# Attention layer: later start for the first compression stage, slot credits for its scratch tiles, and a separate buffer for its raw input

A Trainium2 kernel in Tile, reviewed for correctness before it was run.

## The reference

~~~python
import jax, jax.numpy as jnp
from jax import lax
import numpy as np
D_MODEL = 1024
BATCH = 1
SEQ = 256
DEPTH = 2
HEAD_DIM = 64
ROPE_THETA = 10000.0
EPS = 1e-6
NEG = -1e30
TINY = 1e-30
FORCE_SCORE = 1e9
DIL_PAIRS = ((128, 1), (512, 4), (2048, 16))
N_DIL = 3
A_HEADS_PER_GROUP = 8
A_HEADS = N_DIL * A_HEADS_PER_GROUP
A_BLOCK = 128
A_OUT = A_HEADS_PER_GROUP * HEAD_DIM
B_Q_HEADS = 8
B_KV_HEADS = 2
B_GQA = B_Q_HEADS // B_KV_HEADS
CMP_LEN = 32
CMP_STRIDE = 16
CMP_HIDDEN = 256
SEL_LEN = 64
N_SELECT = 16
WIN = 512
B_BLOCK = 128
B_OUT = B_Q_HEADS * HEAD_DIM
D_FF = 2816
CONV_W = 3
A_QKV = 3 * A_HEADS * HEAD_DIM
B_QD = B_Q_HEADS * HEAD_DIM
B_KV = 3 * 2 * B_KV_HEADS * HEAD_DIM
B_GATE = 3 * B_Q_HEADS
MERGE = 2 * D_MODEL
N_IN = A_QKV + B_QD + B_KV + B_GATE + MERGE
IN_SPLITS = (A_QKV, A_QKV + B_QD, A_QKV + B_QD + B_KV, A_QKV + B_QD + B_KV + B_GATE)
kernel_name = 'hybrid_dilated_nsa_convffn'
def rmsnorm(x, g):
    xf = x.astype(jnp.float32)
    y = xf * lax.rsqrt(jnp.mean(xf * xf, axis=-1, keepdims=True) + EPS)
    return (y * g.astype(jnp.float32)).astype(x.dtype)
def rope_tables(pos):
    half = HEAD_DIM // 2
    inv_freq = ROPE_THETA ** (-jnp.arange(half, dtype=jnp.float32) / half)
    ang = pos.astype(jnp.float32)[:, None] * inv_freq[None, :]
    return jnp.cos(ang), jnp.sin(ang)
def apply_rope(x, cos, sin):
    half = HEAD_DIM // 2
    shape = (cos.shape[0],) + (1,) * (x.ndim - 3) + (half,)
    c = cos.reshape(shape).astype(x.dtype)
    s = sin.reshape(shape).astype(x.dtype)
    x1, x2 = x[..., :half], x[..., half:]
    return jnp.concatenate([x1 * c - x2 * s, x2 * c + x1 * s], axis=-1)
def banded_attention(q, k, v, max_dist, block):
    n, L, hk, g, dh = q.shape
    nb = L // block
    n_prev = -(-max_dist // block)
    qb = q.reshape(n, nb, block, hk, g, dh)
    def band(t):
        tb = t.reshape(n, nb, block, hk, dh)
        tp = jnp.pad(tb, ((0, 0), (n_prev, 0), (0, 0), (0, 0), (0, 0)))
        return jnp.concatenate([tp[:, i:i + nb] for i in range(n_prev + 1)], axis=2)
    kb, vb = band(k), band(v)
    s = jnp.einsum('nbqhgd,nbkhd->nbhgqk', qb, kb, preferred_element_type=jnp.float32) * (dh ** -0.5)
    qpos = jnp.arange(nb)[:, None] * block + jnp.arange(block)[None, :]
    kpos = (jnp.arange(nb)[:, None] - n_prev) * block + jnp.arange((n_prev + 1) * block)[None, :]
    dist = qpos[:, :, None] - kpos[:, None, :]
    valid = (dist >= 0) & (dist <= max_dist) & (kpos[:, None, :] >= 0)
    s = jnp.where(valid[None, :, None, None], s, NEG)
    lse = jax.nn.logsumexp(s, axis=-1)
    p = jnp.exp(s - lse[..., None])
    o = jnp.einsum('nbhgqk,nbkhd->nbqhgd', p.astype(v.dtype), vb)
    return o.reshape(n, L, hk, g, dh), lse.transpose(0, 1, 4, 2, 3).reshape(n, L, hk, g)
def dilated_mixer(q, k, v):
    B, S, _, dh = q.shape
    hpg = A_HEADS_PER_GROUP
    outs, lses = [], []
    for gi, (window, dil) in enumerate(DIL_PAIRS):
        hs = slice(gi * hpg, (gi + 1) * hpg)
        L = S // dil
        Lp = -(-L // A_BLOCK) * A_BLOCK
        def to_sub(t):
            t = t.reshape(B, L, dil, hpg, dh).transpose(0, 2, 1, 3, 4).reshape(B * dil, L, hpg, dh)
            return jnp.pad(t, ((0, 0), (0, Lp - L), (0, 0), (0, 0)))
        o, lse = banded_attention(to_sub(q[:, :, hs])[:, :, :, None], to_sub(k[:, :, hs]),
                                  to_sub(v[:, :, hs]), window // dil, A_BLOCK)
        o = o[:, :L, :, 0].reshape(B, dil, L, hpg, dh).transpose(0, 2, 1, 3, 4).reshape(B, S, hpg, dh)
        lse = lse[:, :L, :, 0].reshape(B, dil, L, hpg).transpose(0, 2, 1, 3).reshape(B, S, hpg)
        outs.append(o)
        lses.append(lse)
    wts = jax.nn.softmax(jnp.stack(lses, axis=0), axis=0)
    o = jnp.sum(wts[..., None] * jnp.stack(outs, axis=0).astype(jnp.float32), axis=0)
    return o.astype(q.dtype).reshape(B, S, A_OUT)
def compress(t, pos_emb, w1, w2):
    B, S, H, dh = t.shape
    r = CMP_LEN // CMP_STRIDE
    nc = S // CMP_STRIDE
    n_cmp = nc - r + 1
    ch = t.reshape(B, nc, CMP_STRIDE, H, dh)
    blk = jnp.concatenate([ch[:, i:i + n_cmp] for i in range(r)], axis=2)
    blk = blk + pos_emb[None, None, :, None, :].astype(t.dtype)
    flat = blk.transpose(0, 1, 3, 2, 4).reshape(B, n_cmp, H, CMP_LEN * dh)
    return jax.nn.gelu(flat @ w1) @ w2
def nsa_mixer(q, k_cmp, v_cmp, k_sel, v_sel, k_win, v_win, gate_logits):
    B, S, H, G, dh = q.shape
    scale = dh ** -0.5
    n_cmp = k_cmp.shape[1]
    n_slc = S // SEL_LEN
    n_sel = min(N_SELECT, n_slc)
    r = CMP_LEN // CMP_STRIDE
    nq = S // B_BLOCK
    cmp_end = jnp.arange(n_cmp) * CMP_STRIDE + CMP_LEN - 1
    blk_ids = jnp.arange(n_slc)
    kb_sel = k_sel.reshape(B, n_slc, SEL_LEN, H, dh).transpose(0, 3, 1, 2, 4)
    vb_sel = v_sel.reshape(B, n_slc, SEL_LEN, H, dh).transpose(0, 3, 1, 2, 4)
    b_idx = jnp.arange(B)[:, None, None, None]
    h_idx = jnp.arange(H)[None, None, :, None]
    q_blocks = q.reshape(B, nq, B_BLOCK, H, G, dh).transpose(1, 0, 2, 3, 4, 5)
    def step(args):
        qb, bi = args
        t = bi * B_BLOCK + jnp.arange(B_BLOCK)
        s = jnp.einsum('bqhgd,bchd->bqhgc', qb, k_cmp, preferred_element_type=jnp.float32) * scale
        valid = (cmp_end[None, :] <= t[:, None])[None, :, None, None, :]
        s_m = jnp.where(valid, s, NEG)
        m = jnp.max(s_m, axis=-1, keepdims=True)
        e = jnp.where(valid, jnp.exp(s_m - m), 0.0)
        p = e / jnp.maximum(jnp.sum(e, axis=-1, keepdims=True), TINY)
        o_cmp = jnp.einsum('bqhgc,bchd->bqhgd', p.astype(v_cmp.dtype), v_cmp)
        imp = jnp.sum(p, axis=3)
        chunk = sum(jnp.pad(imp, ((0, 0), (0, 0), (0, 0), (i, r - 1 - i))) for i in range(r))
        p_slc = chunk.reshape(B, B_BLOCK, H, n_slc, SEL_LEN // CMP_STRIDE).sum(-1)
        cur = t // SEL_LEN
        forced = (blk_ids[None] == 0) | (blk_ids[None] == cur[:, None]) | (blk_ids[None] == cur[:, None] - 1)
        causal_blk = blk_ids[None] * SEL_LEN <= t[:, None]
        score = jnp.where(forced[None, :, None], FORCE_SCORE,
                          jnp.where(causal_blk[None, :, None], p_slc, -1.0))
        _, sel = lax.top_k(score, n_sel)
        kg = kb_sel[b_idx, h_idx, sel].reshape(B, B_BLOCK, H, n_sel * SEL_LEN, dh)
        vg = vb_sel[b_idx, h_idx, sel].reshape(B, B_BLOCK, H, n_sel * SEL_LEN, dh)
        kpos = (sel[..., None] * SEL_LEN + jnp.arange(SEL_LEN)).reshape(B, B_BLOCK, H, n_sel * SEL_LEN)
        s2 = jnp.einsum('bqhgd,bqhkd->bqhgk', qb, kg, preferred_element_type=jnp.float32) * scale
        s2 = jnp.where((kpos <= t[None, :, None, None])[:, :, :, None, :], s2, NEG)
        p2 = jax.nn.softmax(s2, axis=-1)
        o_sel = jnp.einsum('bqhgk,bqhkd->bqhgd', p2.astype(vg.dtype), vg)
        return o_cmp, o_sel
    o_cmp, o_sel = lax.map(step, (q_blocks, jnp.arange(nq)))
    o_cmp = o_cmp.transpose(1, 0, 2, 3, 4, 5).reshape(B, S, H, G, dh)
    o_sel = o_sel.transpose(1, 0, 2, 3, 4, 5).reshape(B, S, H, G, dh)
    o_win, _ = banded_attention(q, k_win, v_win, WIN - 1, B_BLOCK)
    g = jax.nn.sigmoid(gate_logits.reshape(B, S, 3, H, G, 1))
    o = g[:, :, 0] * o_cmp + g[:, :, 1] * o_sel + g[:, :, 2] * o_win
    return o.reshape(B, S, B_OUT)
def causal_dwconv(t, w, b):
    S = t.shape[1]
    tp = jnp.pad(t, ((0, 0), (CONV_W - 1, 0), (0, 0)))
    out = b
    for i in range(CONV_W):
        out = out + w[i] * tp[:, i:i + S]
    return out
def setup_inputs(seed: int = 0) -> dict:
    key = jax.random.key(seed)
    ks = jax.random.split(key, 18)
    def nrm(k, shape, fan):
        return jax.random.normal(k, shape, jnp.float32) * fan ** -0.5
    def gain(k, shape):
        return 1.0 + 0.01 * jax.random.normal(k, shape, jnp.float32)
    return {
        'x': jax.random.normal(ks[0], (BATCH, SEQ, D_MODEL), jnp.float32),
        'norm_mix_g': gain(ks[1], (DEPTH, D_MODEL)),
        'w_in': nrm(ks[2], (DEPTH, D_MODEL, N_IN), D_MODEL),
        'a_q_g': gain(ks[3], (DEPTH, HEAD_DIM)),
        'a_k_g': gain(ks[4], (DEPTH, HEAD_DIM)),
        'b_q_g': gain(ks[5], (DEPTH, HEAD_DIM)),
        'b_k_g': gain(ks[6], (DEPTH, 3, HEAD_DIM)),
        'cmp_pos': 0.02 * jax.random.normal(ks[7], (DEPTH, 2, CMP_LEN, HEAD_DIM), jnp.float32),
        'cmp_w1': nrm(ks[8], (DEPTH, 2, CMP_LEN * HEAD_DIM, CMP_HIDDEN), CMP_LEN * HEAD_DIM),
        'cmp_w2': nrm(ks[9], (DEPTH, 2, CMP_HIDDEN, HEAD_DIM), CMP_HIDDEN),
        'w_proj_a': nrm(ks[10], (DEPTH, A_OUT, D_MODEL), A_OUT),
        'w_proj_b': nrm(ks[11], (DEPTH, B_OUT, D_MODEL), B_OUT),
        'w_out': nrm(ks[12], (DEPTH, D_MODEL, D_MODEL), D_MODEL),
        'norm_ffn_g': gain(ks[13], (DEPTH, D_MODEL)),
        'w_up': nrm(ks[14], (DEPTH, D_MODEL, 2 * D_FF), D_MODEL),
        'conv_w': nrm(ks[15], (DEPTH, CONV_W, D_FF), CONV_W),
        'conv_b': 0.01 * jax.random.normal(ks[16], (DEPTH, D_FF), jnp.float32),
        'w_down': nrm(ks[17], (DEPTH, D_FF, D_MODEL), D_FF),
    }
def reference(x, norm_mix_g, w_in, a_q_g, a_k_g, b_q_g, b_k_g, cmp_pos, cmp_w1, cmp_w2,
              w_proj_a, w_proj_b, w_out, norm_ffn_g, w_up, conv_w, conv_b, w_down):
    B, S, _ = x.shape
    cos, sin = rope_tables(jnp.arange(S))
    n_cmp = S // CMP_STRIDE - CMP_LEN // CMP_STRIDE + 1
    cos_c, sin_c = rope_tables(jnp.arange(n_cmp) * CMP_STRIDE + CMP_LEN - 1)
    for l in range(DEPTH):
        h = rmsnorm(x, norm_mix_g[l])
        proj = h @ w_in[l]
        a_qkv, b_q, b_kv, b_gate, merge = jnp.split(proj, IN_SPLITS, axis=-1)
        a_qkv = a_qkv.reshape(B, S, 3, A_HEADS, HEAD_DIM)
        qa = apply_rope(rmsnorm(a_qkv[:, :, 0], a_q_g[l]), cos, sin)
        ka = apply_rope(rmsnorm(a_qkv[:, :, 1], a_k_g[l]), cos, sin)
        out_a = dilated_mixer(qa, ka, a_qkv[:, :, 2])
        qb = apply_rope(rmsnorm(b_q.reshape(B, S, B_KV_HEADS, B_GQA, HEAD_DIM), b_q_g[l]), cos, sin)
        b_kv = b_kv.reshape(B, S, 3, 2, B_KV_HEADS, HEAD_DIM)
        k_cmp = compress(b_kv[:, :, 0, 0], cmp_pos[l, 0], cmp_w1[l, 0], cmp_w2[l, 0])
        k_cmp = apply_rope(rmsnorm(k_cmp, b_k_g[l, 0]), cos_c, sin_c)
        v_cmp = compress(b_kv[:, :, 0, 1], cmp_pos[l, 1], cmp_w1[l, 1], cmp_w2[l, 1])
        k_sel = apply_rope(rmsnorm(b_kv[:, :, 1, 0], b_k_g[l, 1]), cos, sin)
        k_win = apply_rope(rmsnorm(b_kv[:, :, 2, 0], b_k_g[l, 2]), cos, sin)
        out_b = nsa_mixer(qb, k_cmp, v_cmp, k_sel, b_kv[:, :, 1, 1], k_win, b_kv[:, :, 2, 1], b_gate)
        gate = jax.nn.sigmoid(merge.reshape(B, S, 2, D_MODEL))
        mixed = gate[:, :, 0] * (out_a @ w_proj_a[l]) + gate[:, :, 1] * (out_b @ w_proj_b[l])
        x = x + mixed @ w_out[l]
        h = rmsnorm(x, norm_ffn_g[l])
        g_in, u = jnp.split(h @ w_up[l], 2, axis=-1)
        x = x + (jax.nn.silu(causal_dwconv(g_in, conv_w[l], conv_b[l])) * u) @ w_down[l]
    return x
_drawn_inputs = setup_inputs
def setup_inputs(seed=0):
    import zlib
    import numpy as np
    out = dict(_drawn_inputs(seed))
    spreads = {}
    factors = {'norm_mix_g': 8.0,
     'a_q_g': 8.0,
     'a_k_g': 8.0,
     'b_q_g': 8.0,
     'b_k_g': 8.0,
     'cmp_pos': 8.0,
     'norm_ffn_g': 5.255,
     'conv_b': 7.788}
    for name, (base, spread) in spreads.items():
        noise = np.random.default_rng([zlib.crc32(name.encode()), seed]).standard_normal(out[name].shape)
        drawn = base * np.exp(spread * noise) if base else spread * noise
        out[name] = __import__('jax').numpy.asarray(drawn.astype(out[name].dtype))
    for name, factor in factors.items():
        out[name] = (out[name] * factor).astype(out[name].dtype)
    return out
~~~

## The kernel before

This version passed the check below.

Parts that the change does not touch are left out, as marked.

~~~python
from collections import deque
from contextlib import ExitStack
import numpy as np
import concourse.bass as bass
import concourse.tile as tile
from concourse import mybir
from concourse._compat import with_exitstack
from concourse.masks import make_identity
F32 = mybir.dt.float32
F32R = mybir.dt.float32r
BF16 = mybir.dt.bfloat16
AF = mybir.ActivationFunctionType
ALU = mybir.AluOpType
AX = mybir.AxisListType
PSUM = bass.MemoryType.PSUM
P = 128
D = 1024
S = 256
DEPTH = 2
DFF = 2816
NFT = DFF // P
EPS = 1e-6
NEG = -1e30
TINY = 1e-30
C_GELU = 0.7978845608028654
UW = 2048
A_SEGS = [(kind, hp, g) for hp in range(4) for kind in "qkv" for g in range(3)]
MERGE_AT = (1, 2, 3, 5)
W1_AT = (5, 6, 8, 10)
ORDER = np.concatenate(
    [np.arange(32) * 4 + r for r in (0, 1, 2, 3)] + [P + np.arange(32) * 4 + r for r in (3, 2, 1, 0)])
HALF = (np.concatenate([ORDER[0:64], ORDER[192:256]]), np.concatenate([ORDER[128:192], ORDER[64:128]]))
# ... lines 33 to 52 left out
N_UNITS = len(layer_units())
FFN_AT = [u[0] for u in layer_units()].index("up")
# ... lines 55 to 92 left out
def shape_tables():
# ... lines 94 to 102 left out
    ropec = np.stack([np.tile(cc, (8, 1)), np.tile(sc, (8, 1))], 1)
# ... lines 104 to 134 left out
def block_kernel(ctx, tc, xo_in, ws, g_norm, g_rope, pos, w2, conv, rope_c, ropec_c, mask_c, misc_c, out):
    nc = tc.nc
    V, A, G, T = nc.vector, nc.scalar, nc.gpsimd, nc.tensor
    com = ctx.enter_context(tc.tile_pool(name="com", bufs=1))
    acc_p = ctx.enter_context(tc.tile_pool(name="acc", bufs=3, space=PSUM))
    att_p = ctx.enter_context(tc.tile_pool(name="att", bufs=5, space=PSUM))
    def acc():
        t = acc_p.tile([P, 512], F32, name="acc")
        return t
    def att():
        t = att_p.tile([P, 512], F32, name="att")
        return t
    x = com.tile([P, 9, S], F32, name="x")
    warm = com.tile([P, 32], F32, name="warm")
    G.memset(warm, 0.0)
    gain = com.tile([P, 2 * DEPTH, 8], F32, name="gain")
    ones = com.tile([P, P], F32, name="ones")
    G.memset(ones, 1.0)
    ident = com.tile([P, P], F32, name="ident")
# ... lines 154 to 157 left out
    perm = com.tile([P, 2, P], F32, name="perm")
    masks = com.tile([P, 1152], F32, name="masks")
    misc = com.tile([P, 96], F32, name="misc")
    ropec = com.tile([P, 2, 64], F32, name="ropec")
    cossin = com.tile([P, 2, 2, 64], F32, name="cossin")
# ... lines 163 to 175 left out
    def after(i, j):
        tc.add_manual_dep(i.ins if hasattr(i, "ins") else i, (j.ins if hasattr(j, "ins") else j).name,
                          mybir.DependencyInfo(mybir.DependencyClass.NoSync, mybir.DependencyReason.DATA), reason="order")
    def load_half(i, c0, w):
        raw = com.tile([P, UW // 2], F32, name="raw", bufs=5)
# ... lines 181 to 185 left out
    def prepare(upto):
        while nxt[0] < len(units) and nxt[0] <= upto:
# ... lines 188 to 198 left out
            if u[:3] == ("in", "c11", 1):
                hi, lo = [attn_pool[0].tile([P, UW], F32R, name=n, tag=tag, bufs=1) for n, tag in
                          (("hi1", "bigA"), ("lo1", "bigT"))]
            else:
                hi = pool.tile([P, UW], F32R, name="hi", bufs=nb)
                lo = pool.tile([P, UW], F32R, name="lo", bufs=nb)
            step = w // 4 if (i, w // 4) in early else w // 2
            for c0 in range(0, w, step):
# ... lines 207 to 211 left out
                def halve(i=i, h=hi[:, c], l=lo[:, c], r=raw):
# ... lines 213 to 217 left out
                    if i == 3:
                        after(diff, gate["fin"])
                pend.append((i, halve))
            split[i] = (hi, lo)
            nxt[0] += 1
# ... lines 223 to 226 left out
    def next_unit(ahead=2):
# ... lines 228 to 234 left out
        return split.pop(i)
    side = deque()
    active = []
    chains = []
# ... lines 239 to 243 left out
    def start(g):
        chains.append(g)
        advance(chains, g)
    def tick(depth=5):
# ... lines 248 to 251 left out
        for g in list(active):
            advance(active, g)
        if side and len(active) < depth:
            active.append(side.popleft())
            advance(active, active[-1])
    def drain():
        while side or active or chains:
            tick()
    def mm3(o, a_hi, a_lo, b_hi, b_lo, first, last):
# ... lines 261 to 267 left out
    def new_u(pool=com, name="hT"):
        u = pool.tile([P, 2, 8, S], F32R, name=name)
        sums.clear()
        return u
    def feed(u, m, gi, permute, src=None):
# ... lines 273 to 287 left out
        if m == 0:
            sums["acc"] = com.tile([P, S], F32, name="acc2", bufs=1)
        sq = sums["acc"] if m == 0 else com.tile([P, S], F32, name="sq", bufs=2)
# ... lines 291 to 296 left out
        fin = com.tile([P, S], F32, name="fin", bufs=1)
# ... lines 298 to 305 left out
    def first_squares(src):
        for m in range(0, 8, 2):
            sq = com.tile([P, 2, S], F32, name="sq2", bufs=4)
# ... lines 309 to 313 left out
        sums["fin"] = com.tile([P, S], F32, name="fin", bufs=1)
        gate["fin"] = V.tensor_add(sums["fin"], sq[:, 0], sq[:, 1])
    def rstd_col(late=False):
# ... lines 317 to 319 left out
        r = com.tile([P, 4, 2], F32, name="rstd", bufs=2)
# ... lines 321 to 326 left out
    def diagonal(r):
        sums["dg"] = com.tile([P, S], F32, name="dg", bufs=1)
        for t in range(2):
            A.activation(sums["dg"][:, t * P:(t + 1) * P], ident, AF.Copy, scale=r[:, 2, t:t + 1])
    def rstd_row(r=None):
# ... lines 332 to 335 left out
        rb = com.tile([P, S], F32, name="rb", bufs=1)
        A.copy(rb, ps[:, 0:S])
        return rb
    def run(mms, hooks={}):
        for i, f in enumerate(mms):
            if i in hooks:
                hooks[i]()
            f()
    def feat_major(o, hi, lo, src, ms, nk):
        todo = []
        for k in range(nk):
            todo += [(o, hi[:, k, ms], src[:, 0, k], k == 0, False), (o, hi[:, k, ms], src[:, 1, k], False, False),
                     (o, lo[:, k, ms], src[:, 0, k], False, k == nk - 1)]
        return [lambda a=a: T.matmul(a[0], a[1], a[2], start=a[3], stop=a[4]) for a in todo]
    def attention_layer(l, pool, hT):
        def rsqrt8(o, ss, n, up):
            V.tensor_scalar(ss, ss, up / 64.0, up * EPS, op0=ALU.mult, op1=ALU.add)
            gate["pow"] = G.tensor_tensor(o, ss, mhalf[:, :n], op=ALU.pow)
        qS = pool.tile([P, 2, 4, S], F32R, name="qS")
        tabs = pool.tile([P, 2, 2, 5, 64], F32, name="tabs")
        gr = pool.tile([P, 2, 6, 64], F32, name="gr", tag="pt", bufs=4)
        post = pool.tile([P, 2, 16], F32, name="post")
        w2t = pool.tile([P, 2, 2, 64], F32, name="w2t")
        def rope_loads(queue):
            if l == 0:
                load = queue.dma_start(cossin, rope_c.rearrange("p (a t d) -> p a t d", a=2, t=2))
                after(load, copies[1])
            load = queue.dma_start(gr, bass.AP(tensor=g_rope.tensor, offset=g_rope.offset + l * 768, ap=[[0, P], [1, 768]])
                                   .rearrange("p (a k d) -> p a k d", a=2, k=6))
            if l == 0:
                after(load, copies[1])
        def other_loads():
            nc.sync.dma_start(post, pos[l].rearrange("p (a j) -> p a j", a=2))
            nc.sync.dma_start(w2t, w2[l].rearrange("p (a b d) -> p a b d", a=2, b=2))
            if l == 0:
                nc.sync.dma_start(ropec, ropec_c.rearrange("p (a d) -> p a d", a=2))
                nc.sync.dma_start(misc[:, 0:72], misc_c)
        def table(k0, k1):
            for a in range(2):
                i = G.tensor_tensor(tabs[:, a, :, k0:k1], cossin[:, a, :, None, :].to_broadcast([P, 2, k1 - k0, 64]),
                                    gr[:, a, None, k0:k1, :].to_broadcast([P, 2, k1 - k0, 64]), op=ALU.mult)
                if l == 0 and k0 < 3:
                    after(i, gate["pow"])
        if l:
            rope_loads(nc.sync)
            other_loads()
            table(3, 5)
        tabc = pool.tile([P, 2, 64], F32, name="tabc")
        qscA = pool.tile([P, 2, 4, 3, 2], F32, name="qscA")
        qscH = pool.tile([P, 2, 4, 2, 2], F32, name="qscH")
        qscB = pool.tile([P, 2, 8], F32, name="qscB")
        bigF = pool.tile([P, 2, 16, 2, 16], F32, name="F", tag="bigF", bufs=1)
        def big(n, tag):
            t = pool.tile([P, 2, 4, S], F32R, name=n, tag=tag, bufs=1)
            return t
        gs = pool.tile([P, 2, 3, 8], F32, name="gs")
        kS = pool.tile([P, 2, 4, S], F32R, name="kS")
        vB = pool.tile([P, 2, 2, P], F32, name="vB")
        kraw = pool.tile([P, 2, 2, P], F32, name="kraw", tag="qraw", bufs=4)
        craw = pool.tile([P, 2, 4, 64], F32, name="craw", tag="pt", bufs=4)
        oT = {}
        qkT, vA = {}, {}
        nrm = {}
        def scaled(dst, src, t, r=slice(0, P)):
            return A.activation(dst, src, AF.Copy, scale=nrm["col"][r, 2, t:t + 1])
        ready = {"b": 0, "o": 0, "t": 0, 0: 0, 1: 0, 2: 0, 3: 0}
        def rope_run(raw, kind, t, nh, ksc, fin, pre=None):
            t1 = pool.tile([P, 8, 64], F32, name="t1", bufs=4)[:, :nh]
            A.activation(t1, raw, AF.Square)
            yield
            ss = pool.tile([P, 2, 8], F32, name="rss", bufs=4)
            V.tensor_reduce(ss[:, 0, :nh], t1, axis=AX.X, op=ALU.add)
            rk = ss[:, 1, :nh] if ksc is None else ksc
            rsqrt8(rk, ss[:, 0, :nh], nh, 1.0 if ksc is None else 64.0)
            yield
            for _ in range(3 if ksc is None else 0):
                yield
            if ksc is None:
                V.tensor_tensor(raw, raw, rk[:, :, None].to_broadcast([P, nh, 64]), op=ALU.mult)
            t2 = pool.tile([P, 8, 64], F32, name="t2", bufs=1)[:, :nh]
            V.tensor_tensor(t1, raw, tabs[:, 0, t, kind, None, :].to_broadcast([P, nh, 64]), op=ALU.mult)
            V.tensor_tensor(t2.rearrange("p h (u d) -> p h u d", u=2), swap_halves(raw),
                            tabs[:, 1, t, kind].rearrange("p (u d) -> p u d", u=2)[:, None].to_broadcast([P, nh, 2, 32]),
                            op=ALU.mult)
            V.tensor_add(t1, t1, t2)
            if pre:
                pre(t1)
            yield
            yield
            fin(t1)
        def chunk_in(c, ncols, post_fn):
            ps = [acc(), acc()]
            un = {}
            def unit(kh):
                un[kh] = [z[:, :4 * ncols].rearrange("p (k n) -> p k n", k=4)
                          for z in next_unit(1 if c == "c10" and kh == 1 else 2)]
            def mms(kh, t, ks, first, last):
                for k in ks:
                    tok = slice(t * P, (t + 1) * P)
                    mm3(ps[t][:, :ncols], hT[:, 0, kh * 4 + k, tok], hT[:, 1, kh * 4 + k, tok], un[kh][0][:, k],
                        un[kh][1][:, k], first and k == ks[0], last and k == ks[-1])
            if c == "c11":
                unit(0)
                if l == 0:
                    G.tensor_copy(tabs[:, :, 0, :, 0:1], nrm["col"][:, 2:4, None, 0:1].to_broadcast([P, 2, 5, 1]))
                    table(3, 5)
                for t in range(2):
                    for kh in range(2):
                        if t == 0 and kh == 1:
                            unit(1)
                        mms(kh, t, range(4), kh == 0, kh == 1)
                        if kh == 1:
                            post_fn(t, ps[t])
                        tick()
                return
            for kh in range(2):
                unit(kh)
                if c == "c10" and kh == 1 and l == 0:
                    first_squares(x[:, 1:9])
# ... lines 455 to 472 left out
        def post_c10(t, ps):
            scaled(craw[:, t], ps[:, 0:256].rearrange("p (a d) -> p a d", d=64), t)
            scaled(kraw[:, t, 0], ps[:, 256:384], t)
            gate[4 + l * N_UNITS] = scaled(vB[:, t, 0], ps[:, 384:512], t)
# ... lines 477 to 484 left out
        def rope_b(b, t):
            box = {}
            def pre(r):
                box["rd"] = pool.tile([P, 2, 2, 64], F32, name="rd", bufs=2)
# ... lines 489 to 499 left out
        def post_bq(t, ps):
            raw = pool.tile([P, 8, 64], F32, name="qraw", bufs=4)
# ... lines 502 to 515 left out
        def post_a(c):
            segs = A_SEGS[4 * c:4 * c + 4]
            runs = []
            for i, (kind, hp, g) in enumerate(segs):
                if runs and runs[-1][0] == kind and runs[-1][1] == hp:
                    runs[-1][4] += 1
                else:
                    runs.append([kind, hp, g, i, 1])
            def post(t, ps):
                tok = slice(t * P, (t + 1) * P)
                raw = None
                for kind, hp, g, i, n in runs:
                    src = ps[:, i * P:(i + n) * P]
                    gs_ = list(range(g, g + n))
                    if kind == "v":
                        if hp not in vA:
                            vA[hp] = pool.tile([P, 2, 3, P], F32, name="vA", bufs=2)
# ... lines 533 to 541 left out
                    if (kind, hp) not in qkT:
                        qkT[kind, hp] = pool.tile([P, 3, S], F32, name="qkT", bufs=4)
                    dst = qkT[kind, hp]
                    raw = pool.tile([P, 8, 64], F32, name="qraw", bufs=4)
# ... lines 546 to 576 left out
        def transposed(pt, b0, b1):
            p2 = att()
            for i in range(b0, b1):
                T.transpose(p2[:, (i - b0) * P:(i - b0 + 1) * P], pt[:, i * P:(i + 1) * P], ident)
            n = b1 - b0
            e = pool.tile([P, 4, P], F32, name="pT", bufs=5)
            A.copy(e[:, 0:n], p2[:, :n * P].rearrange("p (a q) -> p a q", a=n))
            return e
        free = {"pt": 4, "pT": 5}
        def take(tag, n):
            while free[tag] < n:
                yield
            free[tag] -= n
        def give(tag, n):
            free[tag] += n
        def job_a(hp):
# ... lines 593 to 595 left out
            mx = pool.tile([P, 2, 7], F32, name="mx", bufs=2)
            nb = pool.tile([P, 2, 4], F32, name="nb", bufs=2)
            ds = pool.tile([P, 2, 4], F32, name="ds", bufs=2)
            dr = pool.tile([P, 2, 4], F32, name="dr", bufs=2)
            rows = [slice(0, 64), slice(64, P)]
            lo, up = rows
            yield from take("pt", 2)
            pts = []
            def maxes(src, a, c, o, w, scale, m):
# ... lines 605 to 623 left out
            def max_seq(s0):
                for a in range(2):
                    pt = pool.tile([P, 896], F32, name="pt", bufs=4)
                    pts.append(pt)
                    maxes(s0[a], a, 0, 0, P, qscA[:, 0, hp, 0, a:a + 1], 0)
                    maxes(s0[a], a, P, P, S, qscA[:, 1, hp, 0, a:a + 1], 3)
# ... lines 630 to 661 left out
            yield
            yield from take("pT", 2)
            e = [transposed(pts[a], 0, 4) for a in range(2)]
            yield
# ... lines 666 to 676 left out
            col_pair(o, [(lambda z: z[:, 0:S], vh(0, 0), [e[h][:, 0:2].rearrange("p a q -> p (a q)") for h in range(2)]),
                         (lambda z: z[:, P:S], vh(1, 0), [e[h][:, 2] for h in range(2)]),
                         (halved(0), vh(0, 1), half_p(3, 0))], True, False)
            give("pT", 2)
            yield from take("pT", 2)
            e = [transposed(pts[a], 4, 7) for a in range(2)]
            give("pt", 2)
            yield
            col_pair(o, [(halved(0), vh(0, 2), half_p(0, 0)), (halved(1), vh(1, 1), half_p(1, 1)),
                         (halved(1), vh(1, 2), half_p(2, 1))], False, True)
            give("pT", 2)
            yield
            split_evac(oT["a"][:, 0, hp], oT["a"][:, 1, hp], o[:, 0:S])
# ... lines 690 to 694 left out
        def job_b(hp, t):
# ... lines 696 to 701 left out
            mx = pool.tile([P, 2, 4], F32, name="mxb", bufs=4)
            d = pool.tile([P, 2, 2, 2], F32, name="db", bufs=6)
            e = []
            def qk(a):
                s = att()
                for i in range(2):
                    T.matmul(s[:, :2 * nk].rearrange("p (b k) -> p b k", b=2), qS[:, a, hp, tok], kS[:, i, kv:4:2, 0:nk],
                             start=i == 0, stop=i == 1)
                return s
            def softmax(a, s):
                pt = pool.tile([P, 896], F32, name="pt", bufs=4)
                for b in range(2):
                    V.tensor_tensor_reduce(out=pt[:, b * nk:(b + 1) * nk], in0=s[:, b * nk:(b + 1) * nk],
                                           in1=masks[:, 896 * t:896 * t + nk],
                                           scale=qscB[:, t, 2 * hp + a:2 * hp + a + 1],
                                           scalar=-3e38, op0=ALU.add, op1=ALU.max, accum_out=mx[:, a, b:b + 1])
                V.tensor_scalar(mx[:, a, 2:4], mx[:, a, 0:2], -1.0, None, op0=ALU.mult)
                for b in range(2):
                    A.activation(pt[:, b * nk:(b + 1) * nk], pt[:, b * nk:(b + 1) * nk], AF.Exp,
                                 bias=mx[:, a, 2 + b:3 + b], accum_out=d[:, 0, b, a:a + 1])
                return pt
            def normalize(a, pt):
                V.reciprocal(d[:, 1, :, a], d[:, 0, :, a])
                V.tensor_tensor(d[:, 1, :, a], d[:, 1, :, a], gs[:, t, 1:3, 2 * hp + a], op=ALU.mult)
                for b in range(2):
                    V.tensor_scalar(pt[:, b * nk:(b + 1) * nk], pt[:, b * nk:(b + 1) * nk], d[:, 1, b, a:a + 1], None,
                                    op0=ALU.mult)
            yield from take("pt", 1)
            s0 = qk(0)
            yield
            p0 = softmax(0, s0)
            s1 = qk(1)
            yield
            normalize(0, p0)
            p1 = softmax(1, s1)
            yield
            yield from take("pT", 2)
            e.append(transposed(p0, 0, 2 * (t + 1)))
            normalize(1, p1)
            yield
            e.append(transposed(p1, 0, 2 * (t + 1)))
            give("pt", 1)
            yield
            o = att()
            col_pair(o, [(lambda z: z[:, 0:P], lambda h, b=b, kt=kt: vB[:, kt, b, kv * 64:(kv + 1) * 64],
                          [e[h][:, b * (t + 1) + kt] for h in range(2)]) for b in range(2) for kt in range(t + 1)], True, True)
            give("pT", 2)
            yield
            V.tensor_copy(ob_all()[:, hp, tok], o[:, 0:P])
            ready["o"] += 1
        def ob_all():
            if "ob" not in hps:
                hps["ob"] = pool.tile([P, 4, S], F32, name="ob_all")
            return hps["ob"]
        Fc = {}
        hps = {}
        pad = pool.tile([P, 16], F32, name="pad")
        G.memset(pad, 0.0)
        def job_cmp1():
            for kv in range(2):
                dup = pool.tile([P, 2, 2, 2, 64], F32, name="cdup", tag="pT", bufs=5)
                for h in range(2):
                    V.tensor_copy(dup[:, h], craw[:, :, 2 * kv + h, None, :].to_broadcast([P, 2, 2, 64]))
                yield
                ps = att()
                for h in range(2):
                    for t in range(2):
                        T.transpose(ps[:, (2 * h + t) * P:(2 * h + t + 1) * P],
                                    dup[:, h, t].rearrange("p a d -> p (a d)"), perm[:, t])
                T2 = pool.tile([P, 2, 264], F32, name="T2", tag="pt", bufs=4)
                for u in range(2):
                    r = slice(64 * u, 64 * u + 64)
                    A.copy(T2[r, :, 1 - u:1 - u + S], ps[r].rearrange("p (h q) -> p h q", h=2))
                if kv == 0:
                    hps["F"] = bigF
                Fv = hps["F"][:, kv]
                G.memset(Fv[:, :, :, 15:16], 0.0)
                for h in range(2):
                    tv = T2[:, h, 1:1 + S].rearrange("p (c j u) -> p u j c", j=8, u=2)
                    for jh in range(2):
                        V.tensor_tensor(Fv[:, 8 * jh:8 * jh + 8, h, 0:15], tv[:, 0, :, jh:15 + jh],
                                        post[:, kv, 8 * jh:8 * jh + 8, None].to_broadcast([P, 8, 15]), op=ALU.add)
                Fc[kv] = Fv
                yield
        def w1_unit(w):
            while len(Fc) < 2:
                tick()
            if w == 0:
                hps["ps"] = att()
            ps = hps["ps"]
            for jp, half in enumerate(next_unit()):
                wv = half.rearrange("p (u v n) -> p u v n", u=2, v=2)
                for kv in range(2):
                    for u in range(2):
                        r = 64 * kv + 32 * u
                        jj = 4 * w + 2 * jp + u
                        T.matmul(ps[r:r + 32, 0:256], hps["F"][:, kv, jj].rearrange("p h c -> p (h c)"), wv[:, u, kv],
                                 start=jj < 2, stop=jj >= 14)
            if w < 3:
                return
            hid = pool.tile([P, 256], F32, name="hid", bufs=1)
            A.copy(hid, ps[:, 0:256])
            hps["hid"] = hid
            side.appendleft(job_cmp2())
        def job_cmp2():
            while ready["b"] < 6:
                yield
            ps = att()
            for i in range(2):
                T.transpose(ps[:, i * P:(i + 1) * P], hps["hid"][:, i * P:(i + 1) * P], ident)
            yield from take("pT", 2)
            gl = pool.tile([P, 4, P], F32, name="gl", tag="pT", bufs=5)
            x4 = gl[:, 0:2].rearrange("p a q -> p (a q)").rearrange("p (b w c) -> p b w c", b=4, w=2)
            A.copy(gl[:, 0:2], ps[:, :256].rearrange("p (a q) -> p a q", a=2))
            xg, hg = gl[:, 2], gl[:, 3]
            V.tensor_add(xg.rearrange("p (b c) -> p b c", b=4), x4[:, :, 0], x4[:, :, 1])
            V.tensor_tensor(hg, xg, xg, op=ALU.mult)
            V.tensor_scalar(hg, hg, 0.044715, 1.0, op0=ALU.mult, op1=ALU.add)
            V.tensor_tensor(hg, hg, xg, op=ALU.mult)
            A.activation(hg, hg, AF.Tanh, scale=C_GELU)
            yield
            V.scalar_tensor_tensor(xg, hg, 1.0, xg, op0=ALU.add, op1=ALU.mult)
            hr = pool.tile([P, 4, P], F32, name="hr", tag="pT", bufs=5)
            V.tensor_scalar(hr.rearrange("p b (h g c) -> p (b h) g c", h=2, g=4),
                            xg.rearrange("p (b c) -> p b c", c=16)[:, :, None, :].to_broadcast([P, 8, 4, 16]),
                            0.5, None, op0=ALU.mult)
            yield
            give("pT", 2)
            cs = pool.tile([P, 4, P], F32, name="cs", tag="vA", bufs=2)
            ps = att()
            for kv in range(2):
                for hh in range(2):
                    T.matmul(ps[:, kv * 64:(kv + 1) * 64], hr[:, 2 * hh + kv], w2t[:, kv, hh], start=hh == 0, stop=hh == 1)
            kc = cs[:, 2].rearrange("p (a d) -> p a d", a=2)
            A.copy(kc, ps[:, :P].rearrange("p (a d) -> p a d", a=2))
            ss = pool.tile([P, 2], F32, name="css")
            t1 = cs[:, 3].rearrange("p (a d) -> p a d", a=2)
            A.activation(t1[:, 0], kc[:, 0], AF.Square, accum_out=ss[:, 0:1])
            rsqrt8(ss[:, 1:2], ss[:, 0:1], 1, 1.0)
            V.tensor_scalar(kc[:, 0], kc[:, 0], ss[:, 1:2], None, op0=ALU.mult)
            V.tensor_tensor(t1[:, 0], kc[:, 0], tabc[:, 0], op=ALU.mult)
            V.tensor_tensor(t1[:, 1].rearrange("p (u d) -> p u d", u=2), swap_halves(kc[:, 0:1])[:, 0],
                            tabc[:, 1].rearrange("p (u d) -> p u d", u=2), op=ALU.mult)
# ... lines 845 to 849 left out
            kf = pool.tile([P, 2, P], F32R, name="kf", tag="hid", bufs=1)
            split_evac(kf[:, 0], kf[:, 1], ps[:, :P])
            vcb = pool.tile([P, 8, 64], F32, name="vcb", tag="vA", bufs=2)
            V.tensor_tensor(vcb, kc[:, 1:2, :].to_broadcast([P, 8, 64]), vbd[:, :, None].to_broadcast([P, 8, 64]), op=ALU.mult)
            yield
            yield from take("pt", 1)
            ps = att()
            pv = ps.rearrange("p (i t h c) -> p i t h c", i=2, t=2, h=8)
            for t in range(2):
                tok = slice(t * P, (t + 1) * P)
                for h in range(8):
                    T.matmul(pv[:, :, t, h], qS[:, h % 2, h // 2, tok], kf[:, :, h * 16:(h + 1) * 16], start=True, stop=True)
                yield
            es = pool.tile([P, 16, 16], F32, name="es", tag="pt", bufs=4)
            e4 = es.rearrange("p (t h) c -> p t h c", t=2)
            for t in range(2):
                V.tensor_tensor(e4[:, t], pv[:, 0, t], cmask[:, t, None, :].to_broadcast([P, 8, 16]), op=ALU.add)
            V.tensor_tensor(e4, e4, pv[:, 1], op=ALU.add)
            V.tensor_tensor(es, es, qscB.rearrange("p t h -> p (t h)")[:, :, None].to_broadcast([P, 16, 16]), op=ALU.mult)
            sm = pool.tile([P, 3, 16], F32, name="sm")
            V.tensor_reduce(sm[:, 0], es, axis=AX.X, op=ALU.max)
            V.tensor_tensor(es, es, sm[:, 0, :, None].to_broadcast([P, 16, 16]), op=ALU.subtract)
            A.activation(es, es, AF.Exp)
            for t in range(2):
                V.tensor_tensor(e4[:, t], e4[:, t], cvalid[:, t, None, :].to_broadcast([P, 8, 16]), op=ALU.mult)
            V.tensor_reduce(sm[:, 1], es, axis=AX.X, op=ALU.add)
            V.tensor_scalar(sm[:, 1], sm[:, 1], TINY, None, op0=ALU.max)
            V.reciprocal(sm[:, 2], sm[:, 1])
            V.tensor_tensor(sm[:, 2].rearrange("p (t h) -> p t h", t=2), sm[:, 2].rearrange("p (t h) -> p t h", t=2),
                            gs[:, :, 0, :], op=ALU.mult)
            V.tensor_tensor(es, es, sm[:, 2, :, None].to_broadcast([P, 16, 16]), op=ALU.mult)
            yield
            p2 = att()
            for t in range(2):
                T.transpose(p2[:, t * P:(t + 1) * P], e4[:, t].rearrange("p h c -> p (h c)"), ident)
            give("pt", 1)
            eT = pool.tile([P, S], F32, name="eT", tag="hid", bufs=1)
            V.tensor_copy(eT, p2[:, :S])
            yield
            while ready["o"] < 8:
                yield
            oT["b"] = big("oTb", "bigF")
            for i in range(2):
                p3 = att()
                for j in range(2):
                    hp = 2 * i + j
                    T.matmul(p3[:, j * S:(j + 1) * S], vcb[:, 2 * hp:2 * hp + 2].rearrange("p h d -> p (h d)"), eT,
                             start=True, stop=True)
                yield
                oc = hps["ob"][:, 2 * i:2 * i + 2]
                V.tensor_add(oc, oc, p3.rearrange("p (a q) -> p a q", a=2))
                split_evac(oT["b"][:, 0, 2 * i:2 * i + 2], oT["b"][:, 1, 2 * i:2 * i + 2], oc)
                ready["t"] += 1
        def job_tables():
            if l == 0:
                other_loads()
                for t in range(2):
                    V.tensor_copy(by_residue(perm[:, t:t + 1], t)[:, 0], ident.rearrange("p (r i) -> p r i", r=4))
            table(2, 3)
            yield
            table(0, 2)
            yield
            i = G.tensor_tensor(tabc, ropec, gr[:, :, 5, :], op=ALU.mult)
            after(i, gate["pow"])
        chunk_in("c10", 512, post_c10)
        chunk_in("c11", 280, post_c11)
        side.append(job_tables())
        side.append(job_cmp1())
        nrm["row"] = rstd_row(nrm["col"])
        if l == 0:
            V.tensor_copy(masks[:, 0:1], nrm["row"][:, 0:1])
            nc.sync.dma_start(masks, mask_c)
        oT["a"] = big("oTa", "bigA")
        chunk_in("bq", 512, post_bq)
        for hp in range(4):
            for t in range(2):
                side.append(job_b(hp, t))
        th = {}
        mT = None
        def merge(ab, m):
            if ab not in th:
                th[ab] = big("th" + ab, "bigT" if ab == "b" else "bigF").rearrange("p a b q -> p (a b) q").bitcast(F32)
            hi, lo = [z.rearrange("p (k n) -> p k n", k=8) for z in next_unit()]
            ps = acc()
            for mt in range(2):
                ms = slice(mt * P, (mt + 1) * P)
                for k in range(8):
                    o = ps[:, mt * S:(mt + 1) * S]
                    T.matmul(o, hi[:, k, ms], hT[:, 0, k], start=k == 0, stop=False)
                    T.matmul(o, hi[:, k, ms], hT[:, 1, k], start=False, stop=False)
                    T.matmul(o, lo[:, k, ms], hT[:, 0, k], start=False, stop=k == 7)
                tick()
            tv = th[ab][:, 2 * m:2 * m + 2]
            V.tensor_tensor(tv, ps.rearrange("p (a q) -> p a q", a=2), nrm["row"][:, None, :].to_broadcast([P, 2, S]), op=ALU.mult)
            A.activation(tv, tv, AF.Tanh, scale=0.5)
        done = 0
        for c in range(9):
            chunk_in(c, 512, post_a(c))
            while done < 4 and (c + 1) * 4 >= 9 * (done + 1):
                side.append(job_a(done))
                done += 1
            if c in MERGE_AT:
                merge("b", MERGE_AT.index(c))
        for ab in "ba":
            if ab == "a":
                for m in range(4):
                    merge("a", m)
            for u in range(2):
                if ab == "a" and u == 0:
                    drain()
                while ready["t"] < 2:
                    tick()
                hi, lo = next_unit()
                hi = hi.rearrange("p (k n) -> p k n", k=4)
                lo = lo.rearrange("p (k n) -> p k n", k=4)
                if ab == "a" and u == 0:
                    mT = com.tile([P, 2, 8, S], F32R, name="hT")
                for mp in range(2):
                    ps = acc()
                    for mt in range(2):
                        ms = slice((2 * mp + mt) * P, (2 * mp + mt + 1) * P)
                        for k in range(4):
                            o = ps[:, mt * S:(mt + 1) * S]
                            T.matmul(o, hi[:, k, ms], oT[ab][:, 0, k], start=k == 0, stop=False)
                            T.matmul(o, hi[:, k, ms], oT[ab][:, 1, k], start=False, stop=False)
                            T.matmul(o, lo[:, k, ms], oT[ab][:, 0, k], start=False, stop=k == 3)
                    m0 = 4 * u + 2 * mp
                    tv = th[ab][:, m0:m0 + 2]
                    V.scalar_tensor_tensor(tv, tv, 1.0, ps.rearrange("p (a q) -> p a q", a=2), op0=ALU.add, op1=ALU.mult)
                    if ab == "b":
                        tick()
                    else:
                        V.tensor_add(tv, tv, th["b"][:, m0:m0 + 2])
                        split_evac(mT[:, 0, m0:m0 + 2], mT[:, 1, m0:m0 + 2], tv)
        return mT
    def out_proj(l, u, mT):
        for m in range(4):
            hi, lo = [z.rearrange("p (k n) -> p k n", k=8) for z in next_unit()]
            for mt in range(2):
                mm = 2 * m + mt
                ps = acc()
                run(feat_major(ps[:, :S], hi, lo, mT, slice(mt * P, (mt + 1) * P), 8))
                for t in range(2):
                    tok = slice(t * P, (t + 1) * P)
                    xs = by_residue(x[:, mm:mm + 1, tok], t)[:, 0]
                    old = xs if l else x[:, mm + 1, tok].rearrange("p (r i) -> p r i", r=4)
                    V.scalar_tensor_tensor(xs, ps[:, tok].rearrange("p (r i) -> p r i", r=4), 0.5, old,
                                           op0=ALU.mult, op1=ALU.add)
                feed(u, mm, 2 * l + 1, False)
        return u
    def ffn_up(l, pool, u, act):
        cw = pool.tile([P, NFT, 4], F32, name="cw")
        nc.sync.dma_start(cw, conv[l].rearrange("p (f i) -> p f i", i=4))
        box = {}
        def unit(hooks, first=False):
            hi, lo = [z.rearrange("p (k n) -> p k n", k=8) for z in next_unit(3)]
            p1 = acc()
            outs = [p1[:, 0:S], att()[:, 0:S] if first else p1[:, S:]]
# ... lines 1008 to 1014 left out
        def post_g(c, p1):
            z = pool.tile([P, 2, S], F32, name="z", bufs=3)
            g = pool.tile([P, 2, S], F32, name="g", bufs=2)
# ... lines 1018 to 1067 left out
    raw = [com.tile([P, UW // 2], F32, name="raw", bufs=5) for _ in range(2)]
# ... lines 1069 to 1077 left out
    mhalf = com.tile([P, 16], F32, name="mhalf")
# ... lines 1079 to 1090 left out
    for l in range(DEPTH):
        with tc.tile_pool(name=f"attn{l}", bufs=1, reuse_waits="tile") as pool:
            attn_pool[0] = pool
            mT = attention_layer(l, pool, hT)
        with tc.tile_pool(name=f"ffn{l}", bufs=1, reuse_waits="tile") as pool:
            ffn_pool[0] = pool
            u = new_u(pool, "u")
            act = pool.tile([P, 2, NFT, S], F32R, name="act")
            pad = pool.tile([P, 16], F32, name="pad")
# ... lines 1100 to 1104 left out
def kernel(**inp):
    import concourse.bacc as _bacc
    from concourse.bass_utils import run_bass_kernel_spmd as _run
    inp = {k: np.asarray(v) for k, v in inp.items()}
    f = np.float32
# ... lines 1110 to 1124 left out
    for name, a in host:
        a = np.ascontiguousarray(a)
        arrays[f"in_{name}_dram"] = a
        args.append(nc.dram_tensor(f"in_{name}_dram", a.shape, mybir.dt.from_np(a.dtype), kind="ExternalInput").ap())
    args.append(nc.dram_tensor("out_0_dram", (D, S), F32, kind="ExternalOutput").ap())
# ... lines 1130 to 1134 left out
~~~

## The change

The first stage of the compressed-key path, `job_cmp1`, moves from before the `bq` projection to just after the first A-head chunk, where it goes to the front of the job queue. Its raw input `craw` must now live longer, so it leaves the rotating `pt` slots and gets its own buffer. Because the stage now runs among the selected/window attention jobs, it takes `pT` and `pt` credits before allocating `cdup` and `T2`, and returns them after each of its two trips. The arithmetic is unchanged.

~~~diff
--- before.py
+++ after.py
@@ -391,9 +391,9 @@
         gs = pool.tile([P, 2, 3, 8], F32, name="gs")
         kS = pool.tile([P, 2, 4, S], F32R, name="kS")
         vB = pool.tile([P, 2, 2, P], F32, name="vB")
         kraw = pool.tile([P, 2, 2, P], F32, name="kraw", tag="qraw", bufs=4)
-        craw = pool.tile([P, 2, 4, 64], F32, name="craw", tag="pt", bufs=4)
+        craw = pool.tile([P, 2, 4, 64], F32, name="craw")
         oT = {}
         qkT, vA = {}, {}
         nrm = {}
         def scaled(dst, src, t, r=slice(0, P)):
@@ -758,8 +758,10 @@
         pad = pool.tile([P, 16], F32, name="pad")
         G.memset(pad, 0.0)
         def job_cmp1():
             for kv in range(2):
+                yield from take("pT", 1)
+                yield from take("pt", 2)
                 dup = pool.tile([P, 2, 2, 2, 64], F32, name="cdup", tag="pT", bufs=5)
                 for h in range(2):
                     V.tensor_copy(dup[:, h], craw[:, :, 2 * kv + h, None, :].to_broadcast([P, 2, 2, 64]))
                 yield
@@ -781,8 +783,10 @@
                     for jh in range(2):
                         V.tensor_tensor(Fv[:, 8 * jh:8 * jh + 8, h, 0:15], tv[:, 0, :, jh:15 + jh],
                                         post[:, kv, 8 * jh:8 * jh + 8, None].to_broadcast([P, 8, 15]), op=ALU.add)
                 Fc[kv] = Fv
+                give("pT", 1)
+                give("pt", 2)
                 yield
         def w1_unit(w):
             while len(Fc) < 2:
                 tick()
@@ -913,9 +917,8 @@
             after(i, gate["pow"])
         chunk_in("c10", 512, post_c10)
         chunk_in("c11", 280, post_c11)
         side.append(job_tables())
-        side.append(job_cmp1())
         nrm["row"] = rstd_row(nrm["col"])
         if l == 0:
             V.tensor_copy(masks[:, 0:1], nrm["row"][:, 0:1])
             nc.sync.dma_start(masks, mask_c)
@@ -944,8 +947,10 @@
             A.activation(tv, tv, AF.Tanh, scale=0.5)
         done = 0
         for c in range(9):
             chunk_in(c, 512, post_a(c))
+            if c == 0:
+                side.appendleft(job_cmp1())
             while done < 4 and (c + 1) * 4 >= 9 * (done + 1):
                 side.append(job_a(done))
                 done += 1
             if c in MERGE_AT:
~~~

## The check

The check is the build for the chip, then a run in the instruction-level simulator with its race detector on. The run must end, and the outputs must be finite and agree with the reference within bounds. The ways it can end:

A. it passes
B. a data race: two accesses to the same memory (SBUF, PSUM or DRAM) that nothing orders, a PSUM bank conflict among them
C. a semaphore race: a wait that different increments can meet, or an increment or clear that is not ordered with a wait and can change what the wait sees
D. deadlock or hang: instructions wait on each other for ever, whether the build finds the cycle, the simulator stops, or the run times out
E. NaN or inf turns up in an output or on the way
F. wrong values: finite, but they differ from the reference by more than the check allows
G. a read of memory that was never written or still holds another tile's data, or an access out of bounds
H. the build refuses the kernel: no space, an operand or instruction that the hardware rules do not allow, or a check of the builder such as low-precision accumulation
I. the chip stops the program with an error

## The review, before the run

**Credits against slots.** `free = {"pt": 4, "pT": 5}`. Each `kv` trip takes one `pT` and two `pt`, allocates one `cdup` and one `T2`, and gives back one and two. The gives come after the last traced reader: the transposes for `cdup`, the `Fv` adds for `T2`. Over two trips the counts balance.

**Hold and wait among generators.** `job_cmp1` may hold one `pT` while waiting for two `pt`. `job_b` holds one `pt` while waiting for two `pT`, and four `pT` remain, so two jobs can always advance. They give `pt` after `transposed(p1, ...)` without another wait. Later `job_b`s can overtake `job_cmp1`, but only eight exist, so it cannot starve for ever.

**Physical slots.** `job_b` pays one `pt` credit but writes two `pt` tiles, so credits do not bound the live tiles. Four jobs in step leave `s1` x4 in `att` waiting for `pt`, with one of five `att` slots left for the transpose that frees `p0`. A `T2` and its `ps` at that moment would be fatal. Taking two `pt` credits allows at most two `job_b`s in flight then: at most four `pt` tiles plus `T2`, with `att` slots to spare. `T2` releases after V work that needs no other job.

The tight variant is `hps["ps"]`, which holds one `att` bank from `w1_unit(0)` to `w1_unit(3)`. Two pairs of `job_b` one tick apart could then fill the other four banks. An assumed four ticks per chunk puts `job_cmp1`'s end about two ticks before `w1_unit(0)`. The remaining `job_b`s then enter one per tick, which does not build that pattern. Two and eight ticks per chunk also come out clear.

**Is the job queued before it is awaited?** `while len(Fc) < 2: tick()` spins for ever if `w1_unit(0)` precedes the `c == 0` append. The call site is hidden. `W1_AT = (5, 6, 8, 10)` exceeds the chunk range 0..8, so half-chunk numbering `2*c+kh` fits: the first call is in chunk 2. `job_cmp2` is still queued by `w1_unit(3)`, so its `vA`, `hid` and `bigF` order barely moves.

**Inputs of the moved job.** `craw` is fully written by `scaled(craw[:, t], ...)` for both `t`. With its own slot, no `pt` rotation has to wait for it. In layer 0 `perm` and `post` come from `job_tables`, still first in `side` and traced during `bq`. `gr` keeps one uncounted `pt` slot, but its readers are GpSimd table products that need no `pt` tile. The `after(i, gate["pow"])` edges still point backwards.

**Reads of unwritten bytes.** `T2` leaves edge columns unwritten. The reader takes only `tv[:, 0]`, columns 1 to 255 in steps of two, which both half-copies write. `Fv` column 15 is memset. This matters more now that `T2` reuses softmax slots, and it holds.

**Capacity.** `craw` adds 2*4*64*4 = 2048 bytes per partition. Visible tiles give about 69 KB in `com` and 120 KB in the attention pool, plus 16 KB per `hi`/`lo` pair. Two pairs reach about 223 KB against 229,376 bytes active, or one pair about 206 KB against the roughly 208 KiB (212,992 bytes) that the Trainium skill's SBUF page calls usable. Either leaves about 6 KB less the hidden tiles. Probably it fits.

**Races and numerics.** All accesses go through Tile-managed tiles with no manual semaphores. PSUM groups, dtypes and arithmetic order are untouched.

**Least trust:** the joint `pt`/`att` slot order while `job_cmp1`, the `job_b`s and the long-lived `w1` bank overlap; next, the 2 KiB for `craw`.

A 64%, B 2%, C 1%, D 17%, E 1%, F 2%, G 2%, H 10%, I 1%.

Forecast: A.

## The result

The version passed the check. It also gave the right result on a Trainium2 chip.

## An earlier try

An earlier version of this change deadlocked:

~~~text
DeadlockException: Deadlock detected!
Tile pt_759 (needed by I-760, InstCustomDveAnt from kernel.py::714) is waiting for a slot of tag 'pt' (without tag= or offset=, a tile's tag is its name) of pool 'attn0' (bufs=4); all of that tag's slots are held by pt_687, pt_696, pt_705, pt_749.
Tile att_830 (needed by I-831, InstMatmult from kernel.py::551) is waiting for a slot of tag 'att' (without tag= or offset=, a tile's tag is its name) of pool 'att' (bufs=5); all of that tag's slots are held by att_702, att_711, att_716, att_781, att_784.
Tile t1_890 (needed by I-891, InstActivation from kernel.py::404) is waiting for a slot of tag 't1' (without tag= or offset=, a tile's tag is its name) of pool 'attn0' (bufs=4); all of that tag's slots are held by t1_591, t1_626, t1_630, t1_817.
Tile qraw_1618 (needed by I-1619, InstActivation from kernel.py::400) is waiting for a slot of tag 'qraw' (without tag= or offset=, a tile's tag is its name) of pool 'attn0' (bufs=4); all of that tag's slots are held by qraw_1172, qraw_1232, qraw_1580, qraw_888.
[cut]
~~~

From that version to this one:

~~~diff
--- before.py
+++ after.py
@@ -753,18 +753,20 @@
             if "ob" not in hps:
                 hps["ob"] = pool.tile([P, 4, S], F32, name="ob_all")
             return hps["ob"]
         Fc = {}
         hps = {}
         pad = pool.tile([P, 16], F32, name="pad")
         G.memset(pad, 0.0)
         def job_cmp1():
             for kv in range(2):
+                yield from take("pT", 1)
+                yield from take("pt", 2)
                 dup = pool.tile([P, 2, 2, 2, 64], F32, name="cdup", tag="pT", bufs=5)
                 for h in range(2):
                     V.tensor_copy(dup[:, h], craw[:, :, 2 * kv + h, None, :].to_broadcast([P, 2, 2, 64]))
                 yield
                 ps = att()
                 for h in range(2):
                     for t in range(2):
                         T.transpose(ps[:, (2 * h + t) * P:(2 * h + t + 1) * P],
                                     dup[:, h, t].rearrange("p a d -> p (a d)"), perm[:, t])
@@ -776,18 +778,20 @@
                     hps["F"] = bigF
                 Fv = hps["F"][:, kv]
                 G.memset(Fv[:, :, :, 15:16], 0.0)
                 for h in range(2):
                     tv = T2[:, h, 1:1 + S].rearrange("p (c j u) -> p u j c", j=8, u=2)
                     for jh in range(2):
                         V.tensor_tensor(Fv[:, 8 * jh:8 * jh + 8, h, 0:15], tv[:, 0, :, jh:15 + jh],
                                         post[:, kv, 8 * jh:8 * jh + 8, None].to_broadcast([P, 8, 15]), op=ALU.add)
                 Fc[kv] = Fv
+                give("pT", 1)
+                give("pt", 2)
                 yield
         def w1_unit(w):
             while len(Fc) < 2:
                 tick()
             if w == 0:
                 hps["ps"] = att()
             ps = hps["ps"]
             for jp, half in enumerate(next_unit()):
                 wv = half.rearrange("p (u v n) -> p u v n", u=2, v=2)
~~~

## Which parts matter

Each of these was run through the same check:

- the change without its part at lines 395 to 395 (from `craw = pool.tile([P, 2, 4, 64], F32, name="craw", tag="pt", bufs=4)`) of the kernel before: deadlocked ("DeadlockException: Deadlock detected! / Tile pt_746 (needed by I-747, InstCustomDveAnt from kernel.py::714) is waiting for a slot of tag 'pt' (without tag= or offset=, a tile's tag is its name) of pool 'attn0' (bufs=4); all of that tag's slots are held by craw_155, pt_687, pt_696, pt_705. / Tile att_814 (needed by I-815, InstMatmult from kernel.py::551) is waiting for a slot of tag 'att' (without tag= or offset=, a tile's tag is its name) of pool 'att' (bufs=5); all of that tag's slots are held by att_693, att_702, att_711, att_716, att_778.")
- the change without its part at lines 762 to 762 (from `dup = pool.tile([P, 2, 2, 2, 64], F32, name="cdup", tag="pT", bufs=5)`) of the kernel before: deadlocked ("DeadlockException: Deadlock detected! / Tile pt_759 (needed by I-760, InstCustomDveAnt from kernel.py::714) is waiting for a slot of tag 'pt' (without tag= or offset=, a tile's tag is its name) of pool 'attn0' (bufs=4); all of that tag's slots are held by pt_687, pt_696, pt_705, pt_749. / Tile att_830 (needed by I-831, InstMatmult from kernel.py::551) is waiting for a slot of tag 'att' (without tag= or offset=, a tile's tag is its name) of pool 'att' (bufs=5); all of that tag's slots are held by att_702, att_711, att_716, att_781, att_784.")

## Why

The build settled the riskiest question, the joint order of the `pt` and `att` slots. Two runs with a part left out show two parts without which it has a cycle.

**The credits.** The earlier try and the run without the two `take` lines print the same first two waits. Tiles and instructions share one numbering (`pt_759 (needed by I-760`), and by counting lines 714 is the `V.tensor_tensor_reduce` in `job_b`'s `softmax`. That function emits five instructions, `qk` two and `normalize` four.

- `pt_687` plus five gives an `att` tile 693, two matmuls, then `pt_696`, `att_702`, `pt_705`, `att_711`. These are `p0` and `s1` of three `job_b`s in step. After two more matmuls, the tiles `mx` and `d` take two numbers, and `att_716` is a fourth job's `s0`.
- `pt_749` is the first job's `p1`. Five instructions and four of `normalize` later, `pt_759` is the second job's `p1`. The same count puts the third job's `p1` at 769, the fourth's `p0` at 775 and its `s1` at `att_781`.
- `att_784` follows directly. A new `job_b` would first number `mx` and `d`, so this fits `ps = att()` in `job_cmp1`.

Now the cycle, in code order. `pt_759` waits for one of `pt_687`, `pt_696`, `pt_705`, `pt_749`. Each is last read by a `transposed` call, which is traced later and needs a new `att` tile. The five `att` holders are read by the second, third and fourth jobs' softmaxes and by the copy into `T2`. Each of those needs `pt_759` or a later `pt` tile, and tiles of one tag are first written in code order. Nothing moves.

With `yield from take("pt", 2)`, four `job_b`s have spent `free["pt"]`, so `job_cmp1` is not traced there. The `att` slot that the first job's `s1` gives back is then not taken by `ps`, and the transposes that free `pt` can proceed. The numbers agree: in the run with `craw` put back, `pt_749` and `att_781` become `pt_746` and `att_778`. That is three fewer, the `cdup` tile and its two copies, and no `att` tile of `job_cmp1` appears among the holders.

**`craw` in its own buffer.** With `tag="pt"` restored, `pt_746`, the first job's `p1`, waits behind `craw_155` and three `p0` tiles. All five `att` slots hold scores: 693, 702, 711, 716 and 778. `craw` can be freed only after the `V.tensor_copy(dup[:, h], craw...)` copies of both trips. Those are traced after two jobs have given their `pt` credits, hence after those jobs' `pT` tiles, so `cdup` comes behind them in its tag. Those `pT` tiles need the blocked transposes. `craw` used a slot that no credit counted. `craw = pool.tile([P, 2, 4, 64], F32, name="craw")` removes that holder.

**The rest.** The credits for `dup` and `T2` are given back after the last traced readers of those tiles. `T2` leaves edge columns unwritten, but `tv[:, 0]` reads only columns 1 to 255 in steps of two. The extra 2048 bytes per partition fit, since the build passed.

**Not settled.** No run is shown of these: the job left in its old place, only one of the two `take` lines, one `pt` credit instead of two, and the gives removed. The wait at line 551, in lines left out, cannot be assigned to a job. The attribution of tile numbers is a count that fits; the tool does not print it.

## On a chip

The printed result says this version also gave the right result on a Trainium2 chip, so little is left open for these inputs. The slot deadlock is decided at build time and does not depend on the chip. Speed, and behaviour over repeated runs, rest on nothing shown.

## The review in hindsight

The forecast was right. The deciding step was: "Four jobs in step leave `s1` x4 in `att` waiting for `pt`, with one of five `att` slots left for the transpose that frees `p0`. A `T2` and its `ps` at that moment would be fatal." The earlier try shows a close variant of that state: three `p0` and one `p1` hold `pt`, four score tiles hold `att`, and `att_784` is in the position of that `ps`. The review also saw that `job_b` pays one `pt` credit for two tiles, which is why counting credits alone would mislead.

One point could have been carried further, `craw`. The review noted that "no `pt` rotation has to wait for it", which is right, but under least trust it listed only "the 2 KiB for `craw`". Putting `craw` back in `pt` deadlocks, and the same slot count would have shown it: one slot fewer, so the first job's `p1` cannot be placed and its `s1` keeps the spare `att` slot.

The tick estimates for the `w1_unit` bank rest on an assumed rate; the pass shows only that the bank causes no deadlock here.

## What to carry to other kernels

When a job moves to a later point in the trace, list every tile that now stays alive across other jobs' allocations, and give long-lived ones their own tag. Count the slots of all tags that the jobs hold together, here `pt` and `att`: a job that takes the last `att` slot while its reader waits in the `pt` order can close a cycle when the work that frees `pt` itself needs an `att` slot. With a hand-written credit scheme, check for every user of the slots whether it pays before its first allocation, and how many tiles one credit stands for.
